# A change to a kernel

A Trainium2 kernel in raw Bass. Each change is traced through the code before it is run; then its result is given, and at the end why.

## The inputs

From the reference program:

~~~python
D_MODEL = 1024
BATCH = 1
SEQ = 256
DEPTH = 1
C_CONV = D_MODEL
K_CONV = 31
HEAD_DIM = 64
N_HEADS = D_MODEL // HEAD_DIM
N_KV_HEADS = N_HEADS // 8
GROUP = N_HEADS // N_KV_HEADS
WINDOW = 128
Q_BLOCK = 128
N_EXPERTS = 32
TOP_K = 4
D_FF = D_MODEL
SWIGLU_LIMIT = 7.0
SWIGLU_ALPHA = 1.702
MOE_BLOCK = 128
EPS = 1e-5
N_GLU = 2 * C_CONV
N_Q = N_HEADS * HEAD_DIM
N_KV = N_KV_HEADS * HEAD_DIM
N_GATE = 2 * D_MODEL
N_IN = N_GLU + N_Q + 2 * N_KV + N_GATE
kernel_name = "hybrid_conformer_swa_sink_alibi_moe"
_drawn_inputs = setup_inputs
def setup_inputs(seed: int = 0) -> dict:
    key = jax.random.key(seed)
    ks = jax.random.split(key, 26)
    f = jnp.float32
    nrm = lambda k, shape, s: jax.random.normal(k, shape, f) * s
    D, F, E = D_MODEL, D_FF, N_EXPERTS
    return {
        "x": nrm(ks[0], (BATCH, SEQ, D), 1.0),
        "g_mix": 1.0 + nrm(ks[1], (D,), 0.05),
        "w_in": nrm(ks[2], (D, N_IN), D ** -0.5),
        "b_in": nrm(ks[3], (N_IN,), 0.02),
        "conv_w": nrm(ks[4], (K_CONV, C_CONV), K_CONV ** -0.5),
        "conv_b": nrm(ks[5], (C_CONV,), 0.02),
        "conv_ln_g": 1.0 + nrm(ks[6], (C_CONV,), 0.05),
        "conv_ln_b": nrm(ks[7], (C_CONV,), 0.02),
        "w_conv_out": nrm(ks[8], (C_CONV, D), C_CONV ** -0.5),
        "b_conv_out": nrm(ks[9], (D,), 0.02),
        "attn_sinks": nrm(ks[10], (N_HEADS,), 0.5),
        "w_attn_out": nrm(ks[11], (N_Q, D), N_Q ** -0.5),
        "b_attn_out": nrm(ks[12], (D,), 0.02),
        "w_out": nrm(ks[13], (D, D), D ** -0.5),
        "g_ffn": 1.0 + nrm(ks[14], (D,), 0.05),
        "w_router": nrm(ks[15], (D, E), D ** -0.5),
        "b_router": nrm(ks[16], (E,), 0.01),
        "w_gate": nrm(ks[17], (E, D, F), D ** -0.5),
        "b_gate": nrm(ks[18], (E, F), 0.02),
        "w_up": nrm(ks[19], (E, D, F), D ** -0.5),
        "b_up": nrm(ks[20], (E, F), 0.02),
        "w_down": nrm(ks[21], (E, F, D), F ** -0.5),
        "b_down": nrm(ks[22], (E, D), 0.02),
        "g_final": 1.0 + nrm(ks[23], (D,), 0.05),
    }
def setup_inputs(seed=0):
    import zlib
    import numpy as np
    out = dict(_drawn_inputs(seed))
    spreads = {}
    factors = {'conv_ln_b': 3.074, 'b_gate': 6.501, 'b_up': 8.0, 'b_down': 6.139}
    for name, (base, spread) in spreads.items():
        noise = np.random.default_rng([zlib.crc32(name.encode()), seed]).standard_normal(out[name].shape)
        drawn = base * np.exp(spread * noise) if base else spread * noise
        out[name] = __import__('jax').numpy.asarray(drawn.astype(out[name].dtype))
    for name, factor in factors.items():
        out[name] = (out[name] * factor).astype(out[name].dtype)
    return out
~~~

## The kernel

This version passes the check below. Parts that the changes do not touch are left out, as marked.

~~~python
import concourse.bass as bass
from concourse import mybir
from contextlib import ExitStack
P = 128
D = 1024
T = 256
TT = T // P
C = D // P
KTAPS = 31
HD = 64
NH = 16
GROUP = 8
NE = 32
TOPK = 4
CAP = 64
# ... lines 16 to 24 left out
SLOTS = 12
PIECE = 2048
COLS = PIECE // C
KPP = PIECE // D
N_GLU, N_Q, N_KV = 2 * D, D, 2 * 2 * HD
GLU_COLS = [off + COLS * i for i in range(D // COLS) for off in (0, D)]
IN_COLS = GLU_COLS + [N_GLU + COLS * i for i in range((N_Q + N_KV + 2 * D) // COLS)]
# ... lines 32 to 34 left out
KV_PIECE = N_GLUP + N_QP
GATE0 = KV_PIECE + 1
NO = D // COLS
NW = D // (P * KPP)
CONV0 = NZ
ATTN0 = NZ + NO
# ... lines 41 to 49 stand in the diff
                  ("conv_ln_b", D), ("b_conv_out", D), ("b_attn_out", D), ("g_ffn", D)):
    VEC[_name] = (_row, _n // P)
    _row += _n // P
VROWS = _row
def build(nc, t_in, out):
# ... lines 55 to 57 left out
    X = mybir.AxisListType.X
    ctx = ExitStack()
    with ctx:
        def sb(name, shape, dt=f32):
            return ctx.enter_context(nc.sbuf_tensor(name, shape, dt))
        def sem(name):
            return ctx.enter_context(nc.semaphore(name))
        ring = sb("ring", [P, SLOTS, PIECE])
        x = sb("x_tok", [P, TT, D])
        xh = sb("x_normed", [P, TT, D])
        hT = sb("hT", [P, C, T])
        u = sb("u_padded", [P, C, KTAPS - 1 + T])
        cv = sb("conv_out", [P, C, T])
        gates = sb("gates", [P, 2 * C, T])
        qT = sb("qT", [P, C, T])
        kpad = sb("kT_zero_padded", [P, 4, T])
# ... lines 74 to 79 left out
        cw = attn[:, P:P + C * KTAPS].rearrange("p (c k) -> p c k", c=C)
        spare = sb("spare_piece", [P, PIECE])
        sigb = sb("glu_sigmoid", [P, 2, 2, T])
        vecs = sb("vectors", [P, VROWS])
# ... lines 84 to 89 stand in the diff
        ndist = sb("minus_distance", [P, 2 * P])
        iota = sb("slot_iota", [P, 2, CAP])
        sinks = sb("sinks", [P, NH])
# ... lines 93 to 99 stand in the diff
        sneg = sb("softmax_minus_max", [P, 2, 2, 4])
        ssum = sb("softmax_sum", [P, 2, 2, 4])
        ssnk = sb("softmax_sink", [P, 2, 2, 4])
# ... lines 103 to 113 left out
        def over(t, off, *dims):
            flat = t[:].rearrange("p a b -> p (a b)") if len(t.shape) == 3 else t[:]
            n = 1
            for d in dims:
                n *= d
            ap = flat[:, off:off + n]
            if len(dims) == 2:
                ap = ap.rearrange("p (a b) -> p a b", a=dims[0])
            if len(dims) == 3:
                ap = ap.rearrange("p (a b c) -> p a b c", a=dims[0], b=dims[1])
            return ap
        cen = cv
        sq = over(u, 0, C, T)
        glu_work = sigb[:].rearrange("p a b c -> p (a b c)")
        ln_means, ln_stds, ln_rstds, ln_sums = (glu_work[:, k * T:(k + 1) * T] for k in range(4))
        oT = qT
        hfT = cv
        rt = over(kpad, 0, 6 * TT, NE).rearrange("p (k t) e -> p k t e", k=6)
        wT = vT[0:NE, :]
# ... lines 133 to 149 stand in the diff
        pos, blockno, eids, zero96, enum = (over(kpad, 96, 96), over(kpad, 192, EXTRA), over(kpad, 208, EXTRA),
                                            over(kpad, 224, 96), over(kpad, 320, NE))
        bank = [ctx.enter_context(nc.psum_tensor(f"bank{i}", [P, 512], f32)) for i in range(8)]
        Y = [[bank[2 * t + h] for h in range(2)] for t in range(TT)]
        A, B, G, DN = bank[4], bank[5], bank[6], bank[7]
        ROUTER_BANKS = ((0, 1), (2, 7))
        x_loaded, vecs_loaded, small_loaded, k_swapped = sem("x_loaded"), sem("vecs_loaded"), sem("small_loaded"), sem("k_swapped")
        bgu_loaded, bdown_loaded, gfin_loaded, out_stored = sem("bgu_loaded"), sem("bdown_loaded"), sem("gfin_loaded"), sem("out_stored")
        moe_full = [sem(f"moe_full{i}") for i in range(MSLOTS)]
        further_full = [sem(f"further_full{i}") for i in range(MPE)]
        slot_full = [sem(f"slot_full{i}") for i in range(SLOTS)]
        piece_done = sem("piece_done")
        consts = sem("consts")
        u_zero, u_ready = sem("u_zero"), sem("u_ready")
        squares, squares_dve, stds = sem("squares"), sem("squares_dve"), sem("stds")
        z_out, gates_on = sem("z_out"), sem("gates_on")
        ln_sq, ln_std, ln_sig = sem("ln_sq"), sem("ln_std"), sem("ln_sig")
        exps, pt_out, ot_out = sem("exps"), sem("pt_out"), sem("ot_out")
        vecsT, cwT, xTp = sem("vecsT"), sem("cwT"), sem("xTp")
        vtr, s_done, pt_done, pv_done, ln_mean, ln_var = (sem("vtr"), sem("s_done"), sem("pt_done"), sem("pv_done"),
                                                          sem("ln_mean"), sem("ln_var"))
        hfT_done, logit_done, rank_done = sem("hfT_done"), sem("logit_done"), sem("rank_done")
        dve = sem("dve_step")
        vecs_out, cw_out, xh_ready, hT_ready, v_out = sem("vecs_out"), sem("cw_out"), sem("xh_ready"), sem("hT_ready"), sem("v_out")
        taps = sem("taps")
# ... lines 175 to 180 stand in the diff
        le_exp, rstd_ready = sem("le_exp"), sem("rstd_ready")
        n_ready, ov_ready, ov_step = sem("n_ready"), sem("ov_ready"), sem("ov_step")
        sel_ready, gathered, xg_out, xT_done, xT_ready = sem("sel_ready"), sem("gathered"), sem("xg_out"), sem("xT_done"), sem("xT_ready")
# ... lines 184 to 190 stand in the diff
            return ring[:, n % SLOTS, :].rearrange("p (c n) -> p c n", c=C)
        def by_rows(n):
            return ring[:, n % SLOTS, :].rearrange("p (k n) -> p k n", k=KPP)
        def arrived(eng, n, later=0):
            eng.wait_ge(slot_full[n % SLOTS], 16 * (n // SLOTS + 1) + 16 * later)
# ... lines 196 to 210 left out
        def _(sp):
# ... lines 212 to 232 left out
            def load(m, e, j):
                sp.dma_start(moe_slot(m), piece_of(e, j)).then_inc(moe_full[m % MSLOTS], 16)
            def first_piece(m, free, value):
                sp.wait_ge(free, value)
                load(m, m // MPE, m % MPE)
# ... lines 238 to 241 left out
            first_piece(SLOTS + 3, pt_done, 12)
            first_piece(SLOTS + 4, pv_done, 4)
            for m in range(1, 8):
                first_piece(m, piece_done, FRONT + m - SLOTS + 1)
# ... lines 246 to 251 stand in the diff
                        continue
                    sp.wait_ge(piece_done, b * MPE + (FRONT + j - MSLOTS + 1))
                    load(r * MPE + j, b, j)
            blocks(sp, expert_pieces)
            sp.wait_ge(n_ready, 1)
            n_blocks = sp.value_load(nblk_i[0:1, 0:1], min_val=NE, max_val=NBLK)
            with sp.If(NE < n_blocks):
                sp.wait_ge(ov_ready, 1)
                sp.wait_ge(piece_done, FRONT + NE * MPE)
                with sp.Fori(NE, NBLK) as b:
                    with sp.If(b < n_blocks):
                        e = sp.value_load(eid_i[0:1, bass.ds(b - NE, 1)], min_val=0, max_val=NE - 1)
                        for j in range(MPE):
# ... lines 265 to 273 stand in the diff
            def step(ins):
                own[0] += 1
                ins.then_inc(consts, 1)
                pool.wait_ge(consts, own[0])
# ... lines 278 to 283 left out
            pool.memset(kpad[:], 0.0).then_inc(k_zeroed, 1)
            pool.dma_start(sinks[:], t_in["attn_sinks"].partition_broadcast(P)).then_inc(small_loaded, 16)
            pool.dma_start(brt[:], t_in["b_router"].partition_broadcast(P)).then_inc(small_loaded, 16)
            pool.dma_start(wrt[:], t_in["w_router"].rearrange("(c p) e -> p c e", p=P)).then_inc(small_loaded, 16)
# ... lines 288 to 310 left out
            for i in range(N_GLUP // 2):
                pool.wait_ge(z_out, 2 * i + 2)
                pool.tensor_tensor(u[:, 2 * i:2 * i + 2, KTAPS - 1:], u[:, 2 * i:2 * i + 2, KTAPS - 1:],
                                   sigb[:, i % 2], ALU.mult).then_inc(u_ready, 1)
# ... lines 315 to 320 stand in the diff
                act.dma_start(vrows[row:row + n, :], t_in[name].rearrange("(c p) -> c p", p=P)).then_inc(vecs_loaded, 16)
            act.dma_start(cwrows, t_in["conv_w"]).then_inc(vecs_loaded, 16)
            act.wait_ge(consts, 3)
            act.preload_act_table(ACT.Sqrt)
            act.wait_ge(x_loaded, 16)
            act.activation(xh[:, 0, :], x[:, 0, :], ACT.Square, accum_out=ss[:, 0, 0:1]).then_inc(squares, 1)
            act.wait_ge(squares, 1)
            act.wait_ge(squares_dve, 1)
            act.activation(std[:, 0, :], ss[:, 0, :], ACT.Sqrt, scale=1.0 / D, bias=eps[:, 0:1]).then_inc(stds, 1)
            act.wait_ge(vecs_out, 1)
            def evacuate(n, dst, func=ACT.Identity):
                act.wait_ge(piece_done, n + 1)
                for j in range(2):
                    last = act.activation(dst[j], bank[n % 3][:, j * T:(j + 1) * T], func,
                                          bias=vec("b_in", IN_COLS[n] // P + j))
                return last.then_inc(z_out, 1)
            for i in range(N_GLUP // 2):
# ... lines 338 to 340 left out
                act.wait_ge(piece_done, 2 * i + 2)
                for j in range(2):
                    last = act.activation(sigb[:, i % 2, j, :], bank[(2 * i + 1) % 3][:, j * T:(j + 1) * T], ACT.Sigmoid,
                                          bias=vec("b_in", IN_COLS[2 * i + 1] // P + j))
# ... lines 345 to 349 left out
            for g in range(2):
                rows = slice(g * HD, (g + 1) * HD)
                act.activation(kpad[rows, 3 * g, :], bank[KV_PIECE % 3][rows, 0:T], ACT.Identity,
                               bias=vec("b_in", IN_COLS[KV_PIECE] // P, rows))
            act.activation(vT[:], bank[KV_PIECE % 3][:, T:2 * T], ACT.Identity,
                           bias=vec("b_in", IN_COLS[KV_PIECE] // P + 1)).then_inc(z_out, 1)
# ... lines 356 to 358 left out
            def gate_piece(i):
                evacuate(GATE0 + i, [gates[:, 2 * i + j, :] for j in range(2)])
            def transposed_probs(q):
                if q >= 1:
                    act.wait_ge(pv_done, q)
                for k in range(3):
                    act.wait_ge(pt_done, 3 * q + k + 1)
                    act.activation(pt[:, k, :], bank[6 + k % 2][:], ACT.Copy).then_inc(pt_out, 1)
            def attention_out(q):
                act.wait_ge(pv_done, q + 1)
                for n in range(TT):
                    last = act.activation(oT[:, 2 * q:2 * q + 2, n * P:(n + 1) * P],
                                          bank[6 + n][:, 0:T].rearrange("p (c s) -> p c s", c=2), ACT.Copy)
                last.then_inc(ot_out, 1)
            def exponentials(q):
                act.wait_ge(s_masked, q + 1)
                for j in range(4):
                    for n, (lo, hi) in enumerate(((0, P), (P, 3 * P))):
                        act.activation(sc[:, q % 2, j, lo:hi], sc[:, q % 2, j, lo:hi], ACT.Exp, scale=SCALE,
                                       bias=sneg[:, q % 2, n, j:j + 1], accum_out=ssum[:, q % 2, n, j:j + 1])
                act.activation(ssnk[:, q % 2], ssnk[:, q % 2], ACT.Exp).then_inc(exps, 1)
# ... lines 380 to 407 stand in the diff
            for t in range(TT):
                act.wait_ge(xnew_ready, t + 1)
# ... lines 410 to 422 stand in the diff
            def moe_block(b, then_gather=True):
# ... lines 424 to 429 stand in the diff
                act.wait_ge(swT_done, b + 2)
                act.activation(swT, B[:, 0:T].rearrange("p (t s) -> p t s", t=TT), ACT.Copy).then_inc(swT_out, 1)
                act.wait_ge(piece_done, b * MPE + (FRONT + 3 * NW))
                act.activation(yb, DN[:], ACT.Copy).then_inc(yb_out, 1)
# ... lines 434 to 439 left out
            with act.If(NE < n_blocks):
                copy_xg(NE)
# ... lines 442 to 454 stand in the diff
            def step(ins):
                own[0] += 1
                ins.then_inc(dve, 1)
                dv.wait_ge(dve, own[0])
            dv.wait_ge(x_loaded, 16)
            dv.scalar_tensor_tensor(xh[:, 1, :], x[:, 1, :], 1.0, x[:, 1, :], ALU.mult, ALU.mult,
                                    accum_out=ss[:, 0, 1:2]).then_inc(squares_dve, 1)
# ... lines 462 to 466 left out
            for t in range(TT):
                dv.tensor_scalar(xh[:, t, :], x[:, t, :], rstd[:, 0, t:t + 1], None, ALU.mult).then_inc(xh_ready, 1)
            g0 = VEC["g_mix"][0]
            for i in range(4):
                dv.wait_ge(xTp, i + 1)
# ... lines 472 to 477 stand in the diff
            dv.wait_ge(small_loaded, 48)
            step(dv.tensor_scalar(sinks8[:], sinks[:], 1.0 / SCALE, None, ALU.mult))
            dv.wait_ge(cw_out, 1)
            with dv.Fori(0, C // 2) as i:
                dv.wait_ge(u_ready, i + 1)
                for k in range(KTAPS):
                    for j in range(2):
                        src = u[:, bass.ds(2 * i + j, 1), k:k + T].rearrange("p a t -> p (a t)")
                        dst = cv[:, bass.ds(2 * i + j, 1), :].rearrange("p a t -> p (a t)")
# ... lines 487 to 493 left out
            dv.wait_ge(taps, C * KTAPS)
            def mask_and_max(q):
                heads = slice(4 * q, 4 * q + 4)
                dv.wait_ge(s_done, q + 1)
                if q == 0:
                    dv.wait_ge(consts, 10)
                if q >= 2:
                    dv.wait_ge(pt_done, 3 * (q - 1))
                for j in range(4):
                    slope = SLOPES[4 * q + j] / SCALE
                    dv.scalar_tensor_tensor(sc[:, q % 2, j, 0:P], ndist[:, P:2 * P], slope,
                                            bank[3][:, j * P:(j + 1) * P], ALU.mult, ALU.add)
                    last = dv.scalar_tensor_tensor(sc[:, q % 2, j, P:3 * P], ndist[:], slope,
                                                   bank[4 + j // 2][:, (j % 2) * T:(j % 2 + 1) * T], ALU.mult, ALU.add)
                step(last)
                dv.reduce_max(smax[:, 0, :], sc[:, q % 2, :, 0:P], axis=X)
                step(dv.reduce_max(smax[:, 1, :], sc[:, q % 2, :, P:3 * P], axis=X))
                snk = sinks8[:, heads].unsqueeze(1).to_broadcast([P, 2, 4])
                step(dv.tensor_tensor(smax[:], smax[:], snk, ALU.max))
                step(dv.tensor_scalar(sneg[:, q % 2], smax[:], -SCALE, None, ALU.mult))
                snk = sinks[:, heads].unsqueeze(1).to_broadcast([P, 2, 4])
                dv.tensor_tensor(ssnk[:, q % 2], sneg[:, q % 2], snk, ALU.add).then_inc(s_masked, 1)
            def divide(q):
                dv.wait_ge(exps, q + 1)
                step(dv.tensor_tensor(ssum[:, q % 2], ssum[:, q % 2], ssnk[:, q % 2], ALU.add))
                step(dv.reciprocal(ssum[:, q % 2], ssum[:, q % 2]))
                for n, (lo, hi) in enumerate(((0, P), (P, 3 * P))):
                    last = dv.tensor_tensor(sc[:, q % 2, :, lo:hi], sc[:, q % 2, :, lo:hi],
                                            ssum[:, q % 2, n, :].unsqueeze(2).to_broadcast([P, 4, hi - lo]), ALU.mult)
                last.then_inc(p_ready, 1)
# ... lines 524 to 536 left out
                def step(ins):
                    own[0] += 1
                    ins.then_inc(ov_step, 1)
                    dv.wait_ge(ov_step, own[0])
# ... lines 541 to 570 left out
                dv.tensor_copy(eid_i[:], eids).then_inc(ov_ready, 1)
            dv.wait_ge(vtr, 1)
# ... lines 573 to 596 stand in the diff
            for i in range(1, NO):
                out_piece(0, i)
            for i in range(NO):
                out_piece(1, i)
                dv.wait_ge(y_out, NO + i + 1)
                dv.tensor_tensor(gates[:, 2 * i:2 * i + 2, :], gates[:, 2 * i:2 * i + 2, :],
# ... lines 603 to 613 stand in the diff
                for i in range(2):
                    dv.wait_ge(hfT_done, 2 * t + i + 1)
                    dv.tensor_tensor(hfT[:, 4 * i:4 * i + 4, t * P:(t + 1) * P],
# ... lines 617 to 632 stand in the diff
            fourth = m8[:, :, TOPK - 1:TOPK].to_broadcast([P, TT, NE])
            dv.tensor_tensor(eq, L, fourth, ALU.is_equal)
            step(dv.tensor_tensor(gt, L, fourth, ALU.is_gt))
# ... lines 636 to 646 left out
            dv.wait_ge(consts, 18)
# ... lines 648 to 664 left out
            def moe_block(b, then_gather=True):
# ... lines 666 to 679 left out
                dv.scalar_tensor_tensor(hidden, uclip, 1.0, gmin, ALU.add, ALU.mult).then_inc(act_ready, 1)
# ... lines 681 to 688 left out
            dv.tensor_scalar(nblk_i[:], nblk_f[:, 0:1], float(NE), None, ALU.add).then_inc(n_ready, 1)
            tokensT(0)
            dv.wait_ge(swT_done, 1)
            dv.tensor_copy(wT, bank[5][0:NE, 0:T]).then_inc(wT_out, 1)
# ... lines 693 to 696 left out
            with dv.If(NE < n_blocks):
                further_blocks()
                select(NE)
                tokensT(NE)
# ... lines 701 to 718 stand in the diff
            pe.wait_ge(vecs_loaded, 16 * (len(VEC) + 1))
            pe.transpose(bank[6][:, 0:VROWS], vrows, ident[0:VROWS, 0:VROWS]).then_inc(vecsT, 1)
            for c in range(C):
# ... lines 722 to 724 left out
            def transpose_x(banks, done):
                for i in range(4):
# ... lines 727 to 731 left out
                    last.then_inc(done, 1)
            pe.wait_ge(xh_ready, TT)
            transpose_x((0, 1, 2, 3), xTp)
            pe.wait_ge(hT_ready, 4)
            def project(n, src):
                arrived(pe, n)
                if n >= 3:
                    m = n - 3
                    if m < NZ:
                        pe.wait_ge(z_out, m + 1)
                    else:
                        pe.wait_ge(y_out, m - NZ + 1)
                w = by_cols(n)
                for j in range(2):
                    for c in range(C):
                        last = pe.matmul(bank[n % 3][:, j * T:(j + 1) * T], w[:, c, j * P:(j + 1) * P], src[:, c, :],
                                         start=(c == 0), stop=(c == C - 1))
                last.then_inc(piece_done, 1)
            def scores(q):
                if q == 0:
# ... lines 752 to 759 stand in the diff
                                         kpad[:, q // 2 * 2:q // 2 * 2 + 2, keys], start=True, stop=True)
                last.then_inc(s_done, 1)
            def turn_probs(q):
                pe.wait_ge(p_ready, q + 1)
                if q >= 1:
                    pe.wait_ge(ot_out, q)
                for k in range(3):
                    if k == 2:
                        pe.wait_ge(pt_out, 3 * q + 1)
                    for j in range(4):
                        last = pe.transpose(bank[6 + k % 2][:, j * P:(j + 1) * P],
                                            sc[:, q % 2, j, k * P:(k + 1) * P], ident[:])
                    last.then_inc(pt_done, 1)
            def attend(q):
                pe.wait_ge(pt_out, 3 * q + 3)
                kv = slice(q // 2 * HD, (q // 2 + 1) * HD)
                for dst, keys, k, start, stop in ((6, 0, 0, True, True), (7, 0, 1, True, False), (7, 1, 2, False, True)):
                    for par in range(2):
                        probs = pt[:, k, :].rearrange("p (c two s) -> p c two s", c=2, two=2)[:, :, par, :]
# ... lines 779 to 786 stand in the diff
            pe.wait_ge(vecs_out, 1)
            for t in range(TT):
# ... lines 789 to 819 stand in the diff
            project(CONV0 + 3, cen)
            pe.wait_ge(ot_out, 4)
            for i in range(NO):
                project(ATTN0 + i, oT)
# ... lines 824 to 834 stand in the diff
                for i in range(2):
                    for j in range(4):
                        c = 4 * i + j
                        last = pe.transpose(bank[ROUTER_BANKS[t][i]][:, j * P:(j + 1) * P],
                                            x[:, t, c * P:(c + 1) * P], ident[:])
                    last.then_inc(hfT_done, 1)
# ... lines 841 to 849 stand in the diff
            for i in range(NW):
                last = residual(1, i)
                last.then_inc(piece_done, 1)
                if i == 1:
# ... lines 854 to 867 stand in the diff
                    for h in range(2):
                        last = pe.matmul(G[h * CAP:(h + 1) * CAP, :], sel[:, t, :], xh[:, t, h * 512:(h + 1) * 512],
# ... lines 870 to 876 left out
            def scatter(ends=False):
                for t in range(TT):
                    for h in range(2):
                        rows = slice(h * CAP, (h + 1) * CAP)
                        last = pe.matmul(Y[t][h][:], swT[rows, t, :], yb[rows, :], start=False, stop=ends)
# ... lines 882 to 906 stand in the diff
                    pe.wait_ge(moe_full[m % MSLOTS], cycle * (16 * CYCLE * MPE // MSLOTS) + 16 * (m // MSLOTS + 1))
                    return moe_slot(m)
# ... lines 909 to 914 left out
            def moe_block(b, piece):
                first = isinstance(b, int) and b == 0
                then_gather = not (isinstance(b, int) and b == NE - 1)
                pe.wait_ge(xT_ready, b + 1)
                product(A, 0, piece, lambda c: xT[:, c % 4, c // 4, :], bgate)
                if first:
# ... lines 921 to 934 stand in the diff
                last.then_inc(actT_done, 1)
                if then_gather:
# ... lines 937 to 944 left out
            pe.wait_ge(xh_ready, 2 * TT)
# ... lines 946 to 980 left out
~~~

## The check

Each version is built for the chip and then run in the instruction-level simulator with its race detector on. The run must end, and the outputs must be finite and agree with the reference within bounds. A version can fail by a data race, a semaphore race, a deadlock, NaN or inf, wrong values, a read of memory that it has not written, or a refusal by the build. The simulator fills memory that was never written with NaN and refuses most reads of bytes that still belong to an earlier tile.

## Change 1, to the kernel above

~~~diff
--- before.py
+++ after.py
@@ -41,9 +41,9 @@
 WOUT0 = NZ + 2 * NO
 FRONT = WOUT0 + NW
 MPE = 3 * NW
-MORE = 6
+MORE = 8
 MSLOTS = SLOTS + MORE
-CYCLE = 3
+CYCLE = 5
 VEC = {}
 _row = 0
 for _name, _n in (("g_mix", D), ("b_in", N_GLU + N_Q + N_KV + 2 * D), ("conv_b", D), ("conv_ln_g", D),
@@ -84,6 +84,7 @@
         rows_d = sb("conv_w_rows_then_biases", [2 * NE, D])
         cwrows = rows_d[0:KTAPS, :]
         ident = sb("ident", [P, P])
+        ident4 = sb("four_idents", [P, NE])
         ones = sb("ones", [P, P])
         ones_h = sb("ones_bf16", [P, P], bf16)
         before = sb("strictly_before", [P, P], bf16)
@@ -93,7 +94,7 @@
         brt = sb("b_router", [P, NE])
         wrt = sb("w_router", [P, C, NE])
         eps = sb("eps", [P, 1])
-        ss = sb("sums_of_squares", [P, 3, TT])
+        ss = sb("sums_of_squares", [P, 4, TT])
         std = sb("stds", [P, 2, TT])
         rstd = sb("rstds", [P, 2, TT])
         smax = sb("softmax_max", [P, 2, 4])
@@ -133,17 +134,21 @@
         logits, member, cnt, flag = (over(kpad, 384, TT, NE), over(kpad, 448, TT, NE), over(kpad, 512, NE),
                                      over(kpad, 544, PASSES - 1, NE))
         more = [spare[:], over(hT, 0, PIECE), over(u, 0, PIECE), attn[:, 0:PIECE], attn[:, PIECE:2 * PIECE],
-                over(qT, 0, PIECE)]
-        gmin, sig, uclip, hidden = (over(gates, 512 * k, 512) for k in range(4))
-        actT, xg, xT, yb = over(gates, 2048, 4, 2, CAP), over(gates, 2560, 512), over(gates, 3072, 4, 2, CAP), over(gates, 3584, 512)
-        bdown = over(cv, 0, D)
+                over(qT, 0, PIECE), over(gates, 0, PIECE), x[:].rearrange("p t d -> p (t d)")]
+        xT, actT = over(gates, PIECE, 4, 2, CAP), over(gates, PIECE + 512, 4, 2, CAP)
+        yb, xg = over(gates, PIECE + 1024, 512), over(gates, PIECE + 1536, 512)
+        sig = xg
+        gmin, hidden = over(cv, 0, 512), over(cv, 512, 512)
+        uclip = hidden
         sel = over(cv, 1024, TT, CAP)
         selw = over(cv, 1152, TT, 2 * CAP)
         swT = over(cv, 1408, TT, P)
         bsel = over(cv, 1664, CAP)
+        bdown = glu_work
         bgate, bup = rows_d[0:NE, :], rows_d[NE:2 * NE, :]
         gfin = glu_work
         ysum = xh
+        logit_parts = over(kpad, 640, TT, P)
         tab = over(gates, 0, EXTRA, (PASSES - 1) * NE)
         tab2 = over(gates, 1536, EXTRA, (PASSES - 1) * NE)
         rel = over(kpad, 0, PASSES - 1, NE)
@@ -175,6 +180,8 @@
         s_masked, p_ready = sem("s_masked"), sem("p_ready")
         ln_cen, ln_z, silu_ready, sums_ready = sem("ln_cen"), sem("ln_z"), sem("silu_ready"), sem("sums_ready")
         residual_done, k_zeroed = sem("residual_done"), sem("k_zeroed")
+        mean_out, ident4_ready, parts_done, parts_out = sem("mean_out"), sem("ident4_ready"), sem("parts_done"), sem("parts_out")
+        logits_out, x_added, bdown_used = sem("logits_out"), sem("x_added"), sem("bdown_used")
         y_out, mixed_ready, xnew_ready = sem("y_out"), sem("mixed_ready"), sem("xnew_ready")
         hfT_ready, le_ready, member_ready, rtr_ready, wT_out = (sem("hfT_ready"), sem("le_ready"), sem("member_ready"),
                                                                 sem("rtr_ready"), sem("wT_out"))
@@ -184,7 +191,7 @@
         selw_ready, swT_done, swT_out = sem("selw_ready"), sem("swT_done"), sem("swT_out")
         gmin_ready, sig_ready, act_steps, act_ready = sem("gmin_ready"), sem("sig_ready"), sem("act_steps"), sem("act_ready")
         actT_done, actT_out, yb_out = sem("actT_done"), sem("actT_out"), sem("yb_out")
-        y_done, ysum_ready = sem("y_done"), sem("ysum_ready")
+        y_done, gain_on, ysum_ready, ysum_ready2 = sem("y_done"), sem("gain_on"), sem("ysum_ready"), sem("ysum_ready2")
         def vec(name, c, rows=slice(0, P)):
             return vecs[rows, VEC[name][0] + c:VEC[name][0] + c + 1]
         def by_cols(n):
@@ -246,6 +253,9 @@
             first_piece(SLOTS + 5, piece_done, ATTN0 + NO)
             for m in range(8, SLOTS):
                 first_piece(m, piece_done, FRONT + m - SLOTS + 1)
+            first_piece(SLOTS + 6, piece_done, FRONT)
+            sp.wait_ge(xh_ready, 2 * TT)
+            first_piece(SLOTS + 7, x_added, 1)
             def expert_pieces(b, r, cycle):
                 for j in range(MPE):
                     if isinstance(b, int) and b * MPE + j < MSLOTS:
@@ -265,9 +275,11 @@
                             sp.wait_ge(piece_done, b * MPE + (FRONT + j - MPE + 1))
                             sp.dma_start(moe_slot(j), piece_of(e, j)).then_inc(further_full[j], 16)
             for t in range(TT):
-                sp.wait_ge(ysum_ready, t + 1)
-                sp.dma_start(out[0, t * P:(t + 1) * P, :], ysum[:, t, :]).then_inc(out_stored, 16)
-            sp.wait_ge(out_stored, 16 * TT)
+                for h, half_ready in enumerate((ysum_ready, ysum_ready2)):
+                    sp.wait_ge(half_ready, t + 1)
+                    sp.dma_start(out[0, t * P:(t + 1) * P, h * 512:(h + 1) * 512],
+                                 ysum[:, t, h * 512:(h + 1) * 512]).then_inc(out_stored, 16)
+            sp.wait_ge(out_stored, 16 * 2 * TT)
         @block.gpsimd
         def _(pool):
             own = [0]
@@ -315,6 +327,10 @@
             pool.wait_ge(cwT, 1)
             pool.dma_start(bgate, t_in["b_gate"]).then_inc(bgu_loaded, 16)
             pool.dma_start(bup, t_in["b_up"]).then_inc(bgu_loaded, 16)
+            pool.wait_ge(silu_ready, 1)
+            pool.dma_start(bdown[0:NE, :], t_in["b_down"]).then_inc(bdown_loaded, 16)
+            pool.wait_ge(bdown_used, 1)
+            pool.dma_start(gfin, t_in["g_final"].partition_broadcast(P)).then_inc(gfin_loaded, 16)
         @block.scalar
         def _(act):
             for name, (row, n) in VEC.items():
@@ -380,28 +396,28 @@
             for i in range(4):
                 gate_piece(i)
             exponentials(0)
+            gate_piece(4)
+            transposed_probs(0)
             act.wait_ge(ln_cen, 1)
             act.wait_ge(u_ready, N_GLUP // 2)
             act.activation(sq, cen[:], ACT.Square).then_inc(ln_sq, 1)
-            gate_piece(4)
             exponentials(1)
             gate_piece(5)
-            act.wait_ge(ln_var, 1)
-            act.activation(ln_stds, bank[7][:, 0:T], ACT.Sqrt, scale=1.0 / D, bias=eps[:, 0:1]).then_inc(ln_std, 1)
-            transposed_probs(0)
-            act.wait_ge(ln_z, 1)
-            act.activation(sq, cen[:], ACT.Sigmoid).then_inc(ln_sig, 1)
-            gate_piece(6)
             attention_out(0)
             transposed_probs(1)
             exponentials(2)
+            gate_piece(6)
+            act.wait_ge(ln_var, 1)
+            act.activation(ln_stds, bank[3][:, 0:T], ACT.Sqrt, scale=1.0 / D, bias=eps[:, 0:1]).then_inc(ln_std, 1)
+            attention_out(1)
+            transposed_probs(2)
+            act.wait_ge(ln_z, 1)
+            act.activation(sq, cen[:], ACT.Sigmoid).then_inc(ln_sig, 1)
             gate_piece(7)
-            attention_out(1)
+            attention_out(2)
             act.wait_ge(z_out, NZ)
             act.activation(gates[:], gates[:], ACT.Sigmoid).then_inc(gates_on, 1)
-            transposed_probs(2)
             exponentials(3)
-            attention_out(2)
             transposed_probs(3)
             attention_out(3)
             act.preload_act_table(ACT.Sqrt)
@@ -410,13 +426,12 @@
                 act.activation(xh[:, t, :], x[:, t, :], ACT.Square, accum_out=ss[:, 1, t:t + 1]).then_inc(squares, 1)
             act.wait_ge(squares, 1 + TT)
             act.activation(std[:, 1, :], ss[:, 1, :], ACT.Sqrt, scale=1.0 / D, bias=eps[:, 0:1]).then_inc(stds, 1)
+            act.preload_act_table(ACT.Exp)
             act.wait_ge(rstd_ready, 1)
-            act.activation(xh[:, 0, :], x[:, 0, :], ACT.Copy, scale=rstd[:, 1, 0:1]).then_inc(xh_ready, 1)
-            act.preload_act_table(ACT.Exp)
+            for t in range(TT):
+                act.activation(xh[:, t, :], x[:, t, :], ACT.Copy, scale=rstd[:, 1, t:t + 1]).then_inc(xh_ready, 1)
             act.wait_ge(le_ready, 1)
             act.activation(rt[:, 4], rt[:, 4], ACT.Exp).then_inc(le_exp, 1)
-            act.dma_start(bdown[0:NE, :], t_in["b_down"]).then_inc(bdown_loaded, 16)
-            act.dma_start(gfin, t_in["g_final"].partition_broadcast(P)).then_inc(gfin_loaded, 16)
             def copy_xg(k):
                 act.wait_ge(gathered, k + 1)
                 act.activation(xg, G[:], ACT.Copy).then_inc(xg_out, 1)
@@ -424,6 +439,7 @@
                 act.wait_ge(gmin_ready, b + 1)
                 act.activation(sig, gmin, ACT.Sigmoid, scale=ALPHA).then_inc(sig_ready, 1)
                 if then_gather:
+                    act.wait_ge(act_steps, 2 * b + 1)
                     copy_xg(b + 1)
                 act.wait_ge(actT_done, b + 1)
                 act.activation(actT, A[:].rearrange("p (k h s) -> p k h s", k=4, h=2), ACT.Copy).then_inc(actT_out, 1)
@@ -442,13 +458,23 @@
                 with act.Fori(NE, NBLK) as b:
                     with act.If(b < n_blocks):
                         moe_block(b)
+            def half_scaled(t):
+                act.wait_ge(rstd_ready, 2 + t)
+                act.wait_ge(gain_on, 2 * t + 1)
+                act.activation(ysum[:, t, 512:], ysum[:, t, 512:], ACT.Copy, scale=rstd[:, 0, t:t + 1]).then_inc(ysum_ready2, 1)
             act.preload_act_table(ACT.Sqrt)
             for t in range(TT):
-                act.wait_ge(xnew_ready, TT + t + 1)
-                act.activation(xh[:, t, :], x[:, t, :], ACT.Square, accum_out=ss[:, 2, t:t + 1]).then_inc(squares, 1)
-                act.wait_ge(squares, 2 + TT + t)
+                act.wait_ge(y_done, t + 1)
+                for h in range(2):
+                    if h == 1:
+                        act.wait_ge(gain_on, 2 * t + 1)
+                    act.activation((gmin, hidden)[h], Y[t][h][:], ACT.Square, accum_out=ss[:, 2 + h, t:t + 1]).then_inc(squares, 1)
+                if t == TT - 1:
+                    half_scaled(t - 1)
+                act.wait_ge(squares_dve, 2 + t)
                 act.activation(std[:, 0, t:t + 1], ss[:, 2, t:t + 1], ACT.Sqrt, scale=1.0 / D,
                                bias=eps[:, 0:1]).then_inc(stds, 1)
+            half_scaled(TT - 1)
         @block.vector
         def _(dv):
             own = [0]
@@ -472,6 +498,8 @@
                 dv.tensor_tensor(hT[:, 2 * i:2 * i + 2, :], bank[i][:].rearrange("p (c t) -> p c t", c=2),
                                  vecs[:, g0 + 2 * i:g0 + 2 * i + 2].unsqueeze(2).to_broadcast([P, 2, T]),
                                  ALU.mult).then_inc(hT_ready, 1)
+            dv.wait_ge(consts, 2)
+            dv.reduce_sum(ident4[:], ident[:].rearrange("p (g e) -> p e g", e=NE), axis=X).then_inc(ident4_ready, 1)
             cb = VEC["conv_b"][0]
             dv.wait_ge(cwT, 1)
             dv.tensor_copy(cw, bank[7][:, 0:C * KTAPS].rearrange("p (c k) -> p c k", c=C)).then_inc(cw_out, 1)
@@ -573,24 +601,25 @@
             dv.tensor_copy(v[:], bank[6][:, 0:T].rearrange("p (t c) -> p t c", t=TT)).then_inc(v_out, 1)
             mask_and_max(0)
             dv.reduce_sum(ln_sums, cv[:].rearrange("p c t -> p t c"), axis=X).then_inc(sums_ready, 1)
+            divide(0)
             dv.wait_ge(ln_mean, 1)
-            step(dv.tensor_scalar(ln_means, bank[7][:, 0:T], 1.0 / D, None, ALU.mult))
+            dv.tensor_scalar(ln_means, bank[3][:, 0:T], 1.0 / D, None, ALU.mult).then_inc(mean_out, 1)
+            dv.wait_ge(mean_out, 1)
             dv.tensor_tensor(cen[:], cv[:], ln_means.unsqueeze(1).to_broadcast([P, C, T]), ALU.subtract).then_inc(ln_cen, 1)
             mask_and_max(1)
-            divide(0)
             dv.wait_ge(ln_sq, 1)
             dv.reduce_sum(ln_sums, sq.rearrange("p c t -> p t c"), axis=X).then_inc(sums_ready, 1)
+            divide(1)
+            mask_and_max(2)
+            divide(2)
             dv.wait_ge(ln_std, 1)
             step(dv.reciprocal(ln_rstds, ln_stds))
             step(dv.tensor_tensor(cen[:], cen[:], ln_rstds.unsqueeze(1).to_broadcast([P, C, T]), ALU.mult))
             for c in range(C):
                 last = dv.tensor_scalar(cen[:, c, :], cen[:, c, :], vec("conv_ln_g", c), vec("conv_ln_b", c), ALU.mult, ALU.add)
             last.then_inc(ln_z, 1)
-            divide(1)
             dv.wait_ge(ln_sig, 1)
             dv.tensor_tensor(cen[:], cen[:], sq, ALU.mult).then_inc(silu_ready, 1)
-            mask_and_max(2)
-            divide(2)
             mask_and_max(3)
             out_piece(0, 0)
             divide(3)
@@ -603,11 +632,11 @@
                                  gates[:, C + 2 * i:C + 2 * i + 2, :], ALU.add).then_inc(mixed_ready, 1)
             g1 = VEC["g_ffn"][0]
             for t in range(TT):
-                if t == 0:
-                    dv.wait_ge(residual_done, 1)
-                else:
-                    dv.wait_ge(piece_done, FRONT)
                 for h in range(2):
+                    if t == 0 or h == 0:
+                        dv.wait_ge(residual_done, t + 1)
+                    else:
+                        dv.wait_ge(piece_done, FRONT)
                     last = dv.tensor_tensor(x[:, t, h * 512:(h + 1) * 512], x[:, t, h * 512:(h + 1) * 512],
                                             bank[3 + 2 * t + h][:], ALU.add)
                 last.then_inc(xnew_ready, 1)
@@ -617,16 +646,18 @@
                                      bank[ROUTER_BANKS[t][i]][:].rearrange("p (c s) -> p c s", c=4),
                                      vecs[:, g1 + 4 * i:g1 + 4 * i + 4].unsqueeze(2).to_broadcast([P, 4, P]),
                                      ALU.mult).then_inc(hfT_ready, 1)
+                dv.wait_ge(parts_done, t + 1)
+                dv.tensor_copy(logit_parts[:, t, :], bank[3][:, t * P:(t + 1) * P]).then_inc(parts_out, 1)
             dv.wait_ge(stds, 2)
             dv.reciprocal(rstd[:, 1, :], std[:, 1, :]).then_inc(rstd_ready, 1)
             dv.wait_ge(rstd_ready, 1)
-            dv.tensor_scalar(xh[:, 1, :], x[:, 1, :], rstd[:, 1, 1:2], None, ALU.mult).then_inc(xh_ready, 1)
             L, gt, eq, cum, le, tmp = logits, rt[:, 0], rt[:, 1], rt[:, 2], rt[:, 4], rt[:, 5]
             dv.wait_ge(logit_done, TT)
             for t in range(TT):
-                last = dv.scalar_tensor_tensor(L[:, t, :], bank[3][:, t * NE:(t + 1) * NE], rstd[:, 1, t:t + 1], brt[:],
-                                               ALU.mult, ALU.add)
-            step(last)
+                last = dv.scalar_tensor_tensor(L[:, t, :], bank[3][:, T + t * NE:T + (t + 1) * NE], rstd[:, 1, t:t + 1],
+                                               brt[:], ALU.mult, ALU.add)
+            last.then_inc(logits_out, 1)
+            dv.wait_ge(logits_out, 1)
             dv.max(m8[:, 0, :], L[:, 0, :])
             step(dv.max(m8[:, 1, :], L[:, 1, :]))
             dv.tensor_tensor(le, L, m8[:, :, 0:1].to_broadcast([P, TT, NE]), ALU.subtract).then_inc(le_ready, 1)
@@ -701,18 +732,21 @@
                 with dv.Fori(NE, NBLK) as b:
                     with dv.If(b < n_blocks):
                         moe_block(b)
+            dv.wait_ge(gfin_loaded, 16)
             for t in range(TT):
                 dv.wait_ge(y_done, t + 1)
-                for h in range(2):
-                    last = dv.tensor_tensor(x[:, t, h * 512:(h + 1) * 512], x[:, t, h * 512:(h + 1) * 512], Y[t][h][:], ALU.add)
-                last.then_inc(xnew_ready, 1)
-            dv.wait_ge(gfin_loaded, 16)
-            dv.wait_ge(xnew_ready, 2 * TT)
-            for t in range(TT):
+                for h in (1, 0):
+                    if h == 0:
+                        dv.wait_ge(squares, 2 + TT + 2 * t)
+                    cols = slice(h * 512, (h + 1) * 512)
+                    dv.tensor_tensor(ysum[:, t, cols], Y[t][h][:], gfin[:, cols], ALU.mult).then_inc(gain_on, 1)
+                dv.wait_ge(squares, 3 + TT + 2 * t)
+                dv.tensor_tensor(ss[:, 2, t:t + 1], ss[:, 2, t:t + 1], ss[:, 3, t:t + 1], ALU.add).then_inc(squares_dve, 1)
                 dv.wait_ge(stds, 3 + t)
                 dv.reciprocal(rstd[:, 0, t:t + 1], std[:, 0, t:t + 1]).then_inc(rstd_ready, 1)
                 dv.wait_ge(rstd_ready, 2 + t)
-                dv.scalar_tensor_tensor(ysum[:, t, :], x[:, t, :], rstd[:, 0, t:t + 1], gfin, ALU.mult, ALU.mult).then_inc(ysum_ready, 1)
+                dv.wait_ge(gain_on, 2 * t + 2)
+                dv.tensor_scalar(ysum[:, t, 0:512], ysum[:, t, 0:512], rstd[:, 0, t:t + 1], None, ALU.mult).then_inc(ysum_ready, 1)
         @block.tensor
         def _(pe):
             pe.wait_ge(consts, 2)
@@ -752,8 +786,12 @@
                     pe.wait_ge(k_swapped, 32)
                 else:
                     pe.wait_ge(s_masked, q)
-                for n in range(TT):
+                for n in (1, 0):
                     keys = slice(0, (n + 1) * P)
+                    if n == 0 and q == 1:
+                        pe.wait_ge(mean_out, 1)
+                    if n == 0 and q == 3:
+                        pe.wait_ge(ln_std, 1)
                     for j in range(2):
                         dst = bank[3][:, j * T:(j + 1) * T] if n == 0 else bank[4 + j][:]
                         last = pe.matmul(dst, qT[:, 2 * q + j, n * P:(n + 1) * P],
@@ -779,8 +817,10 @@
                         last = pe.matmul(bank[dst][par * HD:(par + 1) * HD, 0:T], v[:, keys, kv], probs,
                                          start=start, stop=stop)
                 last.then_inc(pv_done, 1)
-            def sum_over_partitions(done):
-                pe.matmul(bank[7][:, 0:T], ones[:], ln_sums, start=True, stop=True).then_inc(done, 1)
+            def sum_over_partitions(k, masked, done):
+                pe.wait_ge(sums_ready, k + 1)
+                pe.wait_ge(s_masked, masked)
+                pe.matmul(bank[3][:, 0:T], ones[:], ln_sums, start=True, stop=True).then_inc(done, 1)
             for n in range(GATE0 + 1):
                 project(n, hT)
             pe.wait_ge(z_out, GATE0)
@@ -789,31 +829,27 @@
                 last = pe.transpose(bank[6][:, t * P:(t + 1) * P], vT[:, t * P:(t + 1) * P], ident[:])
             last.then_inc(vtr, 1)
             scores(0)
-            for i in range(1, 4):
+            for i in range(1, 5):
                 project(GATE0 + i, hT)
+            sum_over_partitions(0, 1, ln_mean)
             scores(1)
             pe.wait_ge(cw_out, 1)
-            pe.wait_ge(sums_ready, 1)
-            sum_over_partitions(ln_mean)
-            project(GATE0 + 4, hT)
+            pe.wait_ge(v_out, 1)
+            turn_probs(0)
             project(GATE0 + 5, hT)
-            pe.wait_ge(sums_ready, 2)
-            sum_over_partitions(ln_var)
-            pe.wait_ge(v_out, 1)
-            pe.wait_ge(ln_std, 1)
-            turn_probs(0)
-            project(GATE0 + 6, hT)
             attend(0)
             scores(2)
             turn_probs(1)
-            project(GATE0 + 7, hT)
+            project(GATE0 + 6, hT)
+            sum_over_partitions(1, 3, ln_var)
             attend(1)
             scores(3)
+            turn_probs(2)
+            project(GATE0 + 7, hT)
+            attend(2)
             pe.wait_ge(silu_ready, 1)
             project(CONV0, cen)
-            turn_probs(2)
             project(CONV0 + 1, cen)
-            attend(2)
             turn_probs(3)
             project(CONV0 + 2, cen)
             attend(3)
@@ -824,11 +860,13 @@
             def residual(t, i):
                 arrived(pe, WOUT0 + i)
                 pe.wait_ge(mixed_ready, i + 1)
-                for k in range(KPP):
-                    for h in range(2):
+                for h in range(2):
+                    for k in range(KPP):
                         last = pe.matmul(bank[3 + 2 * t + h][:], gates[:, 2 * i + k, t * P:(t + 1) * P],
                                          by_rows(WOUT0 + i)[:, k, h * 512:(h + 1) * 512],
                                          start=(i == 0 and k == 0), stop=(i == NW - 1 and k == KPP - 1))
+                    if t == 1 and h == 0 and i == NW - 1:
+                        last.then_inc(residual_done, 1)
                 return last
             def turn_new_x(t):
                 pe.wait_ge(xnew_ready, t + 1)
@@ -841,9 +879,17 @@
             def router_logits(t):
                 pe.wait_ge(hfT_ready, 2 * t + 2)
                 for c in range(C):
-                    last = pe.matmul(bank[3][:, t * NE:(t + 1) * NE], hfT[:, c, t * P:(t + 1) * P], wrt[:, c, :],
-                                     start=(c == 0), stop=(c == C - 1))
-                last.then_inc(logit_done, 1)
+                    rows = slice(c % 4 * NE, (c % 4 + 1) * NE)
+                    last = pe.matmul(bank[3][rows, t * P:(t + 1) * P], wrt[:, c, :], hfT[:, c, t * P:(t + 1) * P],
+                                     start=(c < 4), stop=(c >= 4))
+                last.then_inc(parts_done, 1)
+            def sum_of_parts(t):
+                pe.wait_ge(parts_out, t + 1)
+                pe.wait_ge(ident4_ready, 1)
+                pe.matmul(bank[3][:, T + t * NE:T + (t + 1) * NE], logit_parts[:, t, :], ident4[:],
+                          start=True, stop=True).then_inc(logit_done, 1)
+            def add_x(t, h):
+                return pe.matmul(Y[t][h][:], ident[:], x[:, t, h * 512:(h + 1) * 512], start=True, stop=False)
             for i in range(NW):
                 last = residual(0, i)
             last.then_inc(residual_done, 1)
@@ -854,14 +900,20 @@
                     turn_new_x(0)
                 if i == 2:
                     router_logits(0)
+            sum_of_parts(0)
             turn_new_x(1)
             router_logits(1)
+            sum_of_parts(1)
+            for t, h in ((0, 0), (0, 1), (1, 0)):
+                add_x(t, h)
             pe.wait_ge(member_ready, 1)
             pe.matmul(bank[4][:, 0:NE], before[:], member_h[:, 0, :], start=True, stop=True)
             pe.matmul(bank[4][:, NE:2 * NE], ones_h[:], member_h[:, 0, :], start=True, stop=False)
             pe.matmul(bank[4][:, NE:2 * NE], before[:], member_h[:, 1, :], start=False, stop=True)
             pe.matmul(bank[4][:, 2 * NE:3 * NE], ones_h[:], member_h[:, 0, :], start=True, stop=False)
             pe.matmul(bank[4][:, 2 * NE:3 * NE], ones_h[:], member_h[:, 1, :], start=False, stop=True).then_inc(rank_done, 1)
+            pe.wait_ge(logits_out, 1)
+            add_x(1, 1).then_inc(x_added, 1)
             def gather(k):
                 pe.wait_ge(sel_ready, k + 1)
                 for t in range(TT):
@@ -882,25 +934,27 @@
                     if ends:
                         last.then_inc(y_done, 1)
             def product(dst, first, piece, lhs, bias):
-                if bias is not None:
-                    rows = slice(0, NE) if bias is bgate else slice(NE, 2 * NE)
-                    for h in range(2):
-                        pe.matmul(dst[h * CAP:(h + 1) * CAP, :], bsel[rows, :], bias[:, h * 512:(h + 1) * 512],
-                                  start=True, stop=False)
                 for i in range(NW):
                     j = first + i
                     w = piece(j)
                     for k in range(KPP):
                         for h in range(2):
                             last = pe.matmul(dst[h * CAP:(h + 1) * CAP, :], lhs(KPP * i + k), w[:, k, h * 512:(h + 1) * 512],
-                                             start=(bias is None and i == 0 and k == 0), stop=(i == NW - 1 and k == KPP - 1))
+                                             start=(i == 0 and k == 0), stop=(i == NW - 1 and k == KPP - 1))
                     last.then_inc(piece_done, 1)
+                    if i == 0 and bias is not None:
+                        rows = slice(0, NE) if bias is bgate else slice(NE, 2 * NE)
+                        for h in range(2):
+                            pe.matmul(dst[h * CAP:(h + 1) * CAP, :], bsel[rows, :], bias[:, h * 512:(h + 1) * 512],
+                                      start=False, stop=False)
             def start_y():
                 pe.wait_ge(wT_out, 1)
                 pe.wait_ge(bdown_loaded, 16)
                 for t in range(TT):
                     for h in range(2):
-                        pe.matmul(Y[t][h][:], wT[:, t * P:(t + 1) * P], bdown[0:NE, h * 512:(h + 1) * 512], start=True, stop=False)
+                        last = pe.matmul(Y[t][h][:], wT[:, t * P:(t + 1) * P], bdown[0:NE, h * 512:(h + 1) * 512],
+                                         start=False, stop=False)
+                last.then_inc(bdown_used, 1)
             def piece_of_cycle(r, cycle):
                 def piece(j):
                     m = r * MPE + j
@@ -921,14 +975,14 @@
                     pe.wait_ge(wT_out, 1)
                 else:
                     pe.wait_ge(swT_out, b)
+                if not first:
+                    pe.wait_ge(yb_out, b)
+                    scatter()
                 product(B, NW, piece, lambda c: xT[:, c % 4, c // 4, :], bup)
                 if then_gather:
                     gather(b + 1)
                 if first:
                     start_y()
-                else:
-                    pe.wait_ge(yb_out, b)
-                    scatter()
                 pe.wait_ge(act_ready, b + 1)
                 for i in range(4):
                     last = pe.transpose(A[:, i * P:(i + 1) * P], hidden[:, i * P:(i + 1) * P], ident[:])
~~~

### Trace

1. Hunks in order.
- MORE 8, so MSLOTS 20; CYCLE 5.
- New `ident4` [P,32]; `ss` grows to 4 rows.
- `more` gains gates[0:2048] and `x`. xT, actT, yb and xg go to gates 2048..4095; gmin and hidden go to cv 0..1023. sig aliases xg, uclip aliases hidden, bdown aliases glu_work. `logit_parts` takes kpad 640..895.
- New semaphores.
- SP: two more first pieces, output stored in halves.
- Pool: loads bdown and gfin.
- ACT: attention/LN order, xh copies, an `act_steps` wait, a new tail.
- DVE: ident4, LN sums from bank 3, residual waits, logits in parts, a new tail.
- PE: scores order, sums in bank 3, schedule, h-outer residual, logits in quadrants, add_x, bias after the first piece, earlier scatter.

2. Ring arithmetic. KPP = 2, NW = 4, MPE = 12. Five blocks hold 60 pieces = 3·20, so each cycle adds 16·60/20 = 48 per slot, as the `moe_full` wait computes. Block 1 j=7 is m=19 (preloaded). j=8 is m=20, waiting for FRONT+12+8-20+1 = FRONT+1, the piece that frees slot 0. Block 31 j=11 is m=383, slot 3. 32 = 6·5+2, and the old 10·3+2 left the same remainder; `blocks` itself is left out.

3. Are the two new slots free when loaded? gates[0:2048] is read last by `residual(1, 3)`, which raises piece_done to FRONT, the value waited for. `x` is read last on ACT by its copies (xh_ready 4 follows them and the squares) and on PE by four `add_x`; DVE's last read of it, the residual add, comes before these through `xnew_ready`. The last `add_x` increments x_added, and the Trainium skill's TensorE page says matmuls complete in program order. Neither wait depends on an expert piece. Closed.

4. Aliases in a block. sig(b) overwrites xg(b) after `gmin_ready`, hence after gate product b, which follows the transposes of xg(b) through `xT_ready`. copy_xg(b+1) waits for `act_steps` 2b+1. Which DVE step raises that is left out; the value fits the multiply by sig being first of two. uclip = hidden makes the printed `scalar_tensor_tensor` elementwise in place. The previous hidden is transposed by PE before up product b ends. cv 0..1023 held hfT, last read before `parts_done`. tab and tab2 still lie over gates, with waits not printed. Slot 18 is last read as m=378, block 31 j=6, in the up product whose result DVE consumes before any further block.

5. glu_work. The bdown DMA waits for silu_ready 1. DVE reads ln_rstds before that, and PE read ln_sums for ln_var earlier still. gfin waits for bdown_used, on the last start_y matmul. DVE waits gfin_loaded before the tail. Closed.

6. Bank 3 in attention.
- The first sum waits for s_masked 1, so mask_and_max(0) has read bank 3. `scores(1)` writes banks 4 and 5 first, then waits for mean_out before bank 3.
- The second sum waits for s_masked 3. `scores(3)` n=0 waits for ln_std, after ACT's bank 3 read.
- Bank 7 in turn_probs(0) is covered by cw_out, bank 6 by v_out.

7. Deadlock in the new order?
- DVE: mask 0, sums, divide 0 (exps 1, after gate 3), mean, cen, mask 1, second sums, divide 1, mask 2, divide 2, ln_std.
- ACT: gate 4, probs 0, square (ln_cen), exps 1, gate 5, out 0, probs 1, exps 2, gate 6, ln_std, out 1, probs 2, sigmoid, gate 7, out 2.
- PE: gate 4, sum, scores 1, turn 0, gate 5, attend 0, scores 2, turn 1, gate 6, second sum, attend 1, scores 3, turn 2, gate 7, attend 2, silu_ready.
- turn 1 needs p_ready 2 and ot_out 1, both reached without the second sum. The second sum needs mask 2, which needs s_done 3 and pt_done 3, both earlier. turn 2 needs ot_out 2, after ln_std. exps 3 needs mask 3, after silu; turn 3 follows CONV0+1. No cycle. ssnk and sneg reuse at q=2 follows exps 1.

8. Router. Four [32,128] outputs lie in separate quadrants. c<4 starts each and c+4 accumulates, which the PSUM page's bank-by-quadrant zero region permits. DVE copies columns 0..127 after parts_done 1. `sum_of_parts(0)` waits for parts_out 1, and router_logits(1) follows it, so no collision on bank 3. Its start clears bits, not the finished logits at 256..287. ident4[p,e] is 1 where p%32 = e, so the product sums the parts. With CAP 64 and 256 tokens PASSES is taken as 4, so flag ends at 640, where logit_parts begins; PASSES is not printed. add_x(1,1) waits for logits_out. Banks 0 to 2 were read before hfT_ready 4.

9. Residual. residual_done 2 comes from bank 5's last matmul, piece_done FRONT from bank 6's; DVE takes each after its own. The two increments are on different instructions.

10. Y and scatter. add_x starts each bank, and start_y and scatter use start=False. scatter(b-1) now runs before up product b. yb_out b follows the previous down product, and swT is overwritten only after this block's later transposes. Closed.

11. Bias after the first piece. start on i=0, k=0 clears each half, then the bias adds; values agree. Can DVE rewrite bsel too early? The up bias now runs after piece_done FRONT+12b+5, where it formerly ran before it. The wait in `select` or in DVE's moe_block is left out; a wait for exactly that count would now race. A wait for the finished up product would not. Open.

12. Tail. squares is 3 on entry; (t,0) makes 4+2t = 2+TT+2t, and (t,1) makes 3+TT+2t. ACT reads Y[t][0] while DVE reads Y[t][1]; then each waits for the other before swapping, so no bank meets two engines. squares_dve 2+t, stds 3+t and rstd_ready 2+t all match. half_scaled waits for gain_on 2t+1, the upper half. Four stores give 64, as SP waits. SBUF grows by about 136 bytes per partition.

13. All printed chains close. The riskiest new access is the piece loaded over `x`, closed by `add_x(1, 1).then_inc(x_added, 1)` with the xh_ready wait. The remaining doubt is a race on bsel behind left-out lines, with the act_steps order second. The forecast is a pass with that reservation.

Verdict before the run: it passes the check (chance of passing: 66 in 100).

### Result

The version passed the check.

## Why change 1 passed

A near version failed with a data race:

~~~text
RaceCondition: Single-core race (core 0)
WRITE(x_tok) without proper synchronization with prior op READ(x_tok) which is Activation instruction #121, but this WRITE is only synchronized with Activation instructions through #119. The current op is SDMA packets on HWDGE queue of SP (qSPDynamicHW) engines 0,1,2,3,4,5,6,7,8,9,10,11,12,13,14,15 (#53 on engine 0).
Prior Instruction I-995 : ACT Activation out=[dt.float32@x_normed_set+1024:[[2048, 128], [1, 1024]]] in=[dt.float32@x_tok_set+1024:[[2048, 128], [1, 1024]], 0, dt.float32@rstds_set+3:[[4, 128], [1, 1]], 0] func=ActivationFunctionType.Copy  update:S[xh_ready]++1
[cut]
~~~

From that version to this one:

~~~diff
--- before.py
+++ after.py
@@ -255,4 +255,5 @@
                 first_piece(m, piece_done, FRONT + m - SLOTS + 1)
             first_piece(SLOTS + 6, piece_done, FRONT)
+            sp.wait_ge(xh_ready, 2 * TT)
             first_piece(SLOTS + 7, x_added, 1)
             def expert_pieces(b, r, cycle):
@@ -460,5 +461,5 @@
             def half_scaled(t):
                 act.wait_ge(rstd_ready, 2 + t)
-                act.wait_ge(gain_on, 2 * t + 2)
+                act.wait_ge(gain_on, 2 * t + 1)
                 act.activation(ysum[:, t, 512:], ysum[:, t, 512:], ACT.Copy, scale=rstd[:, 0, t:t + 1]).then_inc(ysum_ready2, 1)
             act.preload_act_table(ACT.Sqrt)
@@ -466,4 +467,6 @@
                 act.wait_ge(y_done, t + 1)
                 for h in range(2):
+                    if h == 1:
+                        act.wait_ge(gain_on, 2 * t + 1)
                     act.activation((gmin, hidden)[h], Y[t][h][:], ACT.Square, accum_out=ss[:, 2 + h, t:t + 1]).then_inc(squares, 1)
                 if t == TT - 1:
@@ -733,5 +736,7 @@
             for t in range(TT):
                 dv.wait_ge(y_done, t + 1)
-                for h in range(2):
+                for h in (1, 0):
+                    if h == 0:
+                        dv.wait_ge(squares, 2 + TT + 2 * t)
                     cols = slice(h * 512, (h + 1) * 512)
                     dv.tensor_tensor(ysum[:, t, cols], Y[t][h][:], gfin[:, cols], ALU.mult).then_inc(gain_on, 1)
@@ -741,5 +746,5 @@
                 dv.reciprocal(rstd[:, 0, t:t + 1], std[:, 0, t:t + 1]).then_inc(rstd_ready, 1)
                 dv.wait_ge(rstd_ready, 2 + t)
-                dv.wait_ge(gain_on, 2 * t + 1)
+                dv.wait_ge(gain_on, 2 * t + 2)
                 dv.tensor_scalar(ysum[:, t, 0:512], ysum[:, t, 0:512], rstd[:, 0, t:t + 1], None, ALU.mult).then_inc(ysum_ready, 1)
         @block.tensor
~~~

The place most easily broken is the expert piece newly loaded over `x`, `first_piece(SLOTS + 7, x_added, 1)`. Its semaphore covers PE's reads but not ACT's copies. `add_x(1, 1)` waits for `logits_out`, which DVE raises after ACT's `stds` 2 but without waiting for ACT's copies. ACT's copies of `x` into `xh` wait for `rstd_ready` 1, as DVE's logits do, so nothing in that chain places the copies before the load. `sp.wait_ge(xh_ready, 2 * TT)` does: DVE raises `xh_ready` to 2 early and ACT's two copies raise it to 4.

The near version lacks that line. Its message names the pair: a DMA on SP's queue writing `x_tok`, and ACT's Copy I-995, which reads `x_tok` at +1024 with scale `rstds` +3, so the t = 1 copy. SP was synchronized with ACT only through #119, and the Copy is #121.

The rule comes from the message: a DMA write over a buffer that compute on other engines has read needs waits that cover every such reader. The skill's statement that engines synchronize only through semaphores agrees. Before the change `x` was no ring slot, so no such load existed. Matmuls complete in program order on PE, so `x_added` on the last `add_x` covers PE's reads.

On a chip. No chip run of this version is shown, and a pass in the simulator leaves that open.

The trace in hindsight. The forecast was right. Step 3 decided it: it named both the `xh_ready` wait and `x_added` for the load over `x`, and step 13 ranked that access riskiest. Recounted: `xh_ready` 2 + 2 = 4; cycle increment 16·60/20 = 48; m = 378 is slot 18; SBUF growth 128 + 8 = 136 bytes; four stores give 64. Step 4 (the `act_steps` order and the waits of `tab`), step 8 (`PASSES` taken as 4) and step 11 (the `bsel` rewrite) rested on left-out lines. The pass settles the `act_steps` doubt of step 4 and the `bsel` doubt of step 11 for the checker: no race was reported there. It does not by itself show the value of `PASSES`.

To carry over. When a buffer with readers on several engines becomes a DMA prefetch slot, list each engine's last read and check that the issuing queue waits on a semaphore that follows it; one engine's semaphore covers another only where a wait links them.
